# A change to a kernel

A Trainium2 kernel in Tile. Each change is traced through the code before it is run; then its result is given, and at the end why.

## The inputs

From the reference program:

~~~python
D_MODEL = 1024
BATCH = 1
SEQ = 512
DEPTH = 2
GRID_W = 64
CTX_LEN = 256
N_EVEN = (DEPTH + 1) // 2
N_ODD = DEPTH // 2
N_SUB = 3
D_FF = 2816
HEAD_DIM = 64
NA_HEADS = 12
NA_WIN_ROWS = 8
NA_WIN_COLS = 16
NA_QCOL_BLOCK = 16
NA_KCOL_BLOCK = 32
NA_W = NA_HEADS * HEAD_DIM
FNET_GROUPS = 4
FNET_GROUP_DIM = 64
FNET_W = FNET_GROUPS * FNET_GROUP_DIM
IN_EVEN = 3 * NA_W + FNET_W
MIX_EVEN = NA_W + FNET_W
GQA_Q_HEADS = 8
GQA_KV_HEADS = 2
GQA_Q_W = GQA_Q_HEADS * HEAD_DIM
GQA_KV_W = GQA_KV_HEADS * HEAD_DIM
SGU_GROUPS = 4
SGU_CHUNK = 128
SGU_GROUP_DIM = 128
SGU_W = SGU_GROUPS * SGU_GROUP_DIM
IN_ODD = GQA_Q_W + 2 * GQA_KV_W + 2 * SGU_W
MIX_ODD = GQA_Q_W + SGU_W
Q_BLOCK = 128
ROPE_THETA = 10000.0
EPS = 1e-6
NEG_INF = -1e30
kernel_name = "hybrid_natten_fnet_gqa_sgu_macaron_dit"
_drawn_inputs = setup_inputs
def setup_inputs(seed: int = 0) -> dict:
    key = jax.random.key(seed)
    ks = jax.random.split(key, 20)
    D = D_MODEL
    def nrm(k, shape, scale):
        return jax.random.normal(k, shape, jnp.float32) * scale
    return {
        "x": nrm(ks[0], (BATCH, SEQ, D), 1.0),
        "c": nrm(ks[1], (BATCH, D), 1.0),
        "ctx": nrm(ks[2], (BATCH, CTX_LEN, D), 1.0),
        "c_ctx": nrm(ks[3], (D,), 1.0),
        "norm_g": 1.0 + nrm(ks[4], (DEPTH, N_SUB, D), 0.02),
        "w_mod": nrm(ks[5], (DEPTH, D, N_SUB * 3 * D), 0.5 * D ** -0.5),
        "b_mod": nrm(ks[6], (DEPTH, N_SUB * 3 * D), 0.02),
        "ffn_w_gu": nrm(ks[7], (DEPTH, 2, D, 2 * D_FF), D ** -0.5),
        "ffn_w_down": nrm(ks[8], (DEPTH, 2, D_FF, D), D_FF ** -0.5),
        "w_in_ab": nrm(ks[9], (N_EVEN, D, IN_EVEN), D ** -0.5),
        "w_out_ab": nrm(ks[10], (N_EVEN, MIX_EVEN, D), MIX_EVEN ** -0.5),
        "qk_g_a": 1.0 + nrm(ks[11], (N_EVEN, 2, HEAD_DIM), 0.02),
        "rpb_a": nrm(ks[12], (N_EVEN, NA_HEADS, 2 * NA_WIN_ROWS - 1, 2 * NA_WIN_COLS - 1), 0.05),
        "w_in_cd": nrm(ks[13], (N_ODD, D, IN_ODD), D ** -0.5),
        "w_out_cd": nrm(ks[14], (N_ODD, MIX_ODD, D), MIX_ODD ** -0.5),
        "qk_g_d": 1.0 + nrm(ks[15], (N_ODD, 2, HEAD_DIM), 0.02),
        "v_g_c": 1.0 + nrm(ks[16], (N_ODD, SGU_W), 0.02),
        "w_s_c": nrm(ks[17], (N_ODD, SGU_GROUPS, SGU_CHUNK, SGU_CHUNK), SGU_CHUNK ** -0.5),
        "b_s_c": 1.0 + nrm(ks[18], (N_ODD, SGU_GROUPS, SGU_CHUNK), 0.02),
    }
def setup_inputs(seed=0):
    import zlib
    import numpy as np
    out = dict(_drawn_inputs(seed))
    spreads = {}
    factors = {'ctx': 2.768,
     'norm_g': 6.658,
     'qk_g_a': 8.0,
     'rpb_a': 26.195,
     'qk_g_d': 23.169,
     'v_g_c': 37.985,
     'b_s_c': 40.829}
    for name, (base, spread) in spreads.items():
        noise = np.random.default_rng([zlib.crc32(name.encode()), seed]).standard_normal(out[name].shape)
        drawn = base * np.exp(spread * noise) if base else spread * noise
        out[name] = __import__('jax').numpy.asarray(drawn.astype(out[name].dtype))
    for name, factor in factors.items():
        out[name] = (out[name] * factor).astype(out[name].dtype)
    return out
~~~

## The kernel

This version passes the check below. Parts that the changes do not touch are left out, as marked.

~~~python
import math
from itertools import count, cycle
from contextlib import ExitStack, contextmanager, nullcontext
import concourse.bass as bass
import concourse.tile as tile
from concourse import mybir
from concourse._compat import with_exitstack
from concourse.masks import make_identity
F32 = mybir.dt.float32
F32R = mybir.dt.float32r
I32 = mybir.dt.int32
BF16 = mybir.dt.bfloat16
AF = mybir.ActivationFunctionType
ALU = mybir.AluOpType
AX = mybir.AxisListType
PSUM = bass.MemoryType.PSUM
DRAM = bass.MemoryType.DRAM
P = 128
D = 1024
KT = D // P
S = 512
CTX = 256
T = S + CTX
NTT = T // P
CHUNKS = ((4, 3, 3, 3, 3, 2, 2, 2), (3, 3, 3, 3, 3, 3, 2, 2))
NACT = 3
NSLOT = 6
NWM = 2
W0, W1 = 3, 1
L0, L1 = 1, 3
TAIL = 2
LC = (0, 1)
SHE = 1.1
NRI = 8
PV = 2
EV = 3
SHO = 0.45
NDIRECT = (5, 3, 3, 3)
HD = 64
EPS = 1e-6
NA = 768
KEY0 = (0, 64, 192, 256)
LAT = (0, S)
CT = (S, CTX)
LA, LB = (0, 256), (256, 256)
@with_exitstack
def hybrid_backbone_kernel(ctx: ExitStack, tc: tile.TileContext, A: dict, out: bass.AP):
    nc = tc.nc
    V, ACT, PE, POOL = nc.vector, nc.scalar, nc.tensor, nc.gpsimd
    const = ctx.enter_context(tc.tile_pool(name="const", bufs=1))
    big = ctx.enter_context(tc.tile_pool(name="big", bufs=1))
    sm = ctx.enter_context(tc.tile_pool(name="sm", bufs=2))
    wraw = ctx.enter_context(tc.tile_pool(name="wraw", bufs=2))
    dram = ctx.enter_context(tc.tile_pool(name="dram", bufs=1, space=DRAM))
    def opened(name, **kw):
        es = ExitStack()
        return es.enter_context(tc.tile_pool(name=name, bufs=1, reuse_waits="tile", **kw)), es.close
    psum = {"a": ctx.enter_context(tc.tile_pool(name="psa", bufs=1, space=PSUM)), "n": 0}
    def set_psum(name, kind):
        if psum.get("kind") != kind:
            if "close" in psum:
                psum["close"]()
            psum["kind"] = kind
            psum["b"], psum["close"] = opened(name, space=PSUM)
    def bank(part=None):
        if part is None:
            psum["n"] += 1
            part = psum["n"] % 2
        if psum["kind"] == "single" and part:
            return psum["b"].tile([P, 512], F32, tag="pb", name="pb", bufs=4)
        return psum["a"].tile([P, 512], F32, tag="ps", name="ps", bufs=4)
    def bank2():
        return psum["b"].tile([P, 1024], F32, tag="pp", name="pp", bufs=2)
    ident = const.tile([P, P], F32, name="ident")
    make_identity(nc, ident)
    ones = const.tile([P, P], F32, name="ones")
    POOL.memset(ones, 1.0)
    ng = const.tile([P, 6, KT], F32, name="ng")
    bmod = const.tile([P, 2, 72], F32, name="bmod")
    mod = const.tile([P, 2, 2, 72], F32, name="mod")
    gsc = const.tile([P, 2, 6, KT], F32, name="gsc")
    hgt = const.tile([P, 2, 6, KT], F32, name="hgt")
    hh = big.tile([P, KT, T], F32R, tag="hh", name="hh")
    hl = big.tile([P, KT, T], F32R, tag="hl", name="hl")
    st = {"x": big.tile([P, KT, T], F32, tag="x", name="x")}
    def load_constants(pool, l, shape):
        name = ("ab", "cd")[l]
        g = pool.tile([P, 2], F32, name="gq")
        nc.sync.dma_start(g, A["gqk_" + name])
        V.tensor_scalar(g[:, 0:1], g[:, 0:1], -HD ** -0.5, None, ALU.mult)
        res = [g]
        for a, sh in (("sel_", [P] + shape), ("bsel_", [32 + shape[1], shape[0], P])):
            o = pool.tile(sh, F32R, name=a + name)
            nc.gpsimd.dma_start(o, A[a + name])
            res.append(o)
        return res
    def vec_index(col0):
        return 1 if col0 >= S else 0
    pending = []
    down_last, act_last = [], []
    def pump(n=1):
        for _ in range(n):
            if pending:
                try:
                    next(pending[0])
                except StopIteration:
                    pending.pop(0)
    def drain():
        while pending:
            pump()
    def load_silc(tiles, d0, n):
        for v, t in enumerate(tiles):
            nc.sync.dma_start(t, A["cb"][:, v, d0:d0 + n])
            ACT.activation(t, t, AF.Silu)
        return tiles
    def mod_row(w, junk, silc, vecs, outs, behind=()):
        for v in vecs:
            with issue_after(behind):
                V.tensor_tensor_reduce(junk, w, silc[v], 1.0, 0.0, ALU.mult, ALU.add, outs[v])
    def mod_finish(l, s, kind, vecs, k0=0, k1=8):
        m0 = s * 24 + kind * 8
        for v in vecs:
            md = mod[:, l, v, m0 + k0:m0 + k1]
            V.tensor_tensor(md, md, bmod[:, l, m0 + k0:m0 + k1], op=ALU.add)
            if kind == 1:
                V.scalar_tensor_tensor(gsc[:, v, l * 3 + s, k0:k1], md, 1.0, ng[:, l * 3 + s, k0:k1], ALU.add, ALU.mult)
            if kind == 2:
                V.tensor_scalar(hgt[:, v, l * 3 + s, k0:k1], md, 0.5 if s != 1 else 1.0, None, ALU.mult)
    def job_tiles(fp, kind):
        if kind == 0:
            return [fp.tile([P, 512], F32, tag="silc%d" % v, name="silc", bufs=1) for v in range(2)]
        return fp.tile([P, 512], F32, tag="wm", name="wm", bufs=NWM)
    def mod_jobs(items):
        jobs = []
        for hf in range(2):
            for n, (l, s, kind, vecs) in enumerate(items):
                for kt in range(8):
                    def job(fp, state, behind, l=l, s=s, kind=kind, vecs=vecs, kt=kt, hf=hf, n=n):
                        if n == 0 and kt == 0:
                            state["silc"] = load_silc(job_tiles(fp, 0), hf * 512, 512)
                        if kt == 0 and hf == 1:
                            state["part"] = sm.tile([P, 2, 8], F32, tag="mpart", name="mpart")
# ... lines 143 to 145 left out
                        junk = fp.tile([P, 512], BF16, tag="junk", name="junk", bufs=1)
# ... lines 147 to 155 left out
    def sqrt_table():
        d = sm.tile([P, 1], F32, tag="warm", name="warm")
        tc.keep_in_program_order(ACT.activation(d, ones[:, 0:1], AF.Sqrt))
    def rsqrt_sqrt(y, v, pool, shape, tag):
        t = pool.tile(shape, F32, tag=tag, name=tag)
        ACT.activation(y, v, AF.Sqrt)
        V.reciprocal(y, y)
        V.tensor_tensor(t, y, y, op=ALU.mult)
        V.tensor_tensor(t, t, v, op=ALU.mult)
        V.tensor_scalar(t, t, -0.5, 1.5, ALU.mult, ALU.add)
        V.tensor_tensor(y, y, t, op=ALU.mult)
    def rsqrt_newton(y, v, pool, shape, tag):
        t = pool.tile(shape, F32, tag=tag, name=tag)
        V.tensor_scalar(y.bitcast(I32), v.bitcast(I32), -0.5, float(0x5F3759DF), ALU.mult, ALU.add)
        for _ in range(3):
            V.scalar_tensor_tensor(t, y, -0.5, y, ALU.mult, ALU.mult)
            V.tensor_tensor(t, t, v, op=ALU.mult)
            V.scalar_tensor_tensor(y, t, 1.5, y, ALU.add, ALU.mult)
    class Norm:
        def __init__(self, c0, n, l, s, newton=False, room=None, tail=0):
            self.tail = tail
            self.c0, self.n, self.l, self.s, self.newton = c0, n, l, s, newton
            self.room = room or (lambda: sm.tile([P, 512], F32, tag="t2", name="t2"))
            self.acc = sm.tile([P, 512], F32, tag="nacc", name="nacc", bufs=2)
        def add(self, kt):
            xs = st["x"][:, kt, self.c0:self.c0 + self.n]
            if kt == 0:
                self.terms = [self.acc]
                ACT.activation(self.acc[:, :self.n], xs, AF.Square)
            else:
                sq = self.room()
                ACT.activation(sq[:, :self.n], xs, AF.Square)
                if kt >= KT - self.tail:
                    self.terms.append(sq)
                    return
                V.tensor_tensor(self.acc[:, :self.n], self.acc[:, :self.n], sq[:, :self.n], op=ALU.add)
        def sums(self):
# ... lines 193 to 198 left out
            ms = sm.tile([P, 4], F32, tag="ms", name="ms")
            V.tensor_scalar(ms[:, :nt], ps[:, :nt], 1.0 / D, EPS, ALU.mult, ALU.add)
            y = sm.tile([P, 4], F32, tag="ry", name="ry")
            (rsqrt_newton if self.newton else rsqrt_sqrt)(y[:, :nt], ms[:, :nt], sm, [P, nt], "rt")
            self.dg = sm.tile([P, 512], F32, tag="nacc", name="dg", bufs=2)
            V.tensor_tensor(self.dg[:, :self.n].rearrange("p (a b) -> p a b", a=nt), ident[:, None, :].broadcast_to([P, nt, P]),
                            y[:, :nt, None].broadcast_to([P, nt, P]), op=ALU.mult)
        def spread(self):
            self.rb = bank(vec_index(self.c0))
            with issue_after(down_last):
                PE.matmul(self.rb[:, :self.n], ones, self.dg[:, :self.n], start=True, stop=True)
        def tile(self, kt):
            c0, n, l, s = self.c0, self.n, self.l, self.s
            v = vec_index(c0)
            t = sm.tile([P, 512], F32, tag="t2", name="t2")
            V.scalar_tensor_tensor(t[:, :n], st["x"][:, kt, c0:c0 + n], gsc[:, v, l * 3 + s, kt:kt + 1], self.rb[:, :n], ALU.mult, ALU.mult)
            sh = mod[:, l, v, s * 24 + kt:s * 24 + kt + 1]
            hi = hh[:, kt, c0:c0 + n]
            ACT.activation(hi, t[:, :n], AF.Identity, bias=sh)
            V.scalar_tensor_tensor(hl[:, kt, c0:c0 + n], t[:, :n], sh, hi, ALU.add, ALU.subtract)
        def steps(self, w0=1, w1=2):
            for _ in range(w0):
                yield
            self.sums()
            for _ in range(w1):
                yield
            self.spread()
            for kt in range(KT):
                self.tile(kt)
    def wsplit(pool, r, bufs, tag="w", eng=V):
        n = r.shape[-1]
        h = pool.tile([P, n], F32R, tag=tag + "h", name="wh", bufs=bufs)
        lo = pool.tile([P, n], F32R, tag=tag + "l", name="wl", bufs=bufs)
        ACT.copy(h, r)
        eng.tensor_tensor(lo, r, h, op=ALU.subtract)
        return h, lo
    def wload(src, n=2048, parts=2):
        r = wraw.tile([P, 2048], F32, tag="wr", name="wr")
        nc.sync.dma_start(r[:, :n], src)
        return [r[:, i * n // parts:(i + 1) * n // parts] for i in range(parts)]
    def by_k(w, k=KT):
        h, lo = (a.rearrange("p (k c) -> p k c", k=k) for a in w)
        return [(h[:, i], lo[:, i]) for i in range(k)]
    def mm3(o, wh, wl, rh, rl, start, stop, again=False):
        PE.matmul(o, wh, rh, start=start, stop=False, skip_group_check=again)
        PE.matmul(o, wh, rl, start=False, stop=False, skip_group_check=again)
        return PE.matmul(o, wl, rh, start=False, stop=stop, skip_group_check=again)
    def issue_after(ins):
        return tc.issue_after(ins[0].ins) if ins else nullcontext()
    def mmh(o, w, kt, cs, c0, n, start, stop):
        return mm3(o, w[kt][0][:, cs], w[kt][1][:, cs], hh[:, kt, c0:c0 + n], hl[:, kt, c0:c0 + n], start, stop)
    def residual(ps_ap, dt, c0, n, l, s):
        xs = st["x"][:, dt, c0:c0 + n]
        return V.scalar_tensor_tensor(xs, ps_ap, hgt[:, vec_index(c0), l * 3 + s, dt:dt + 1], xs, ALU.mult, ALU.add)
    def fill(w, src, eng=V, behind=()):
        h, lo = w
        n = src.shape[-1]
        with issue_after(behind):
            ACT.copy(h[:, :n], src)
        eng.tensor_tensor(lo[:, :n], src, h[:, :n], op=ALU.subtract)
        return w
    LEAD = V
    def lead_ffn(fi):
        lp, close = opened("lead%d" % fi, side="right")
        wide = [[lp.tile([P, 1536], F32R, tag="%s%d" % (q, a), name="lead" + q) for q in "hl"] for a in range(4)]
        ws = [[tuple(w[:, i * 512:(i + 1) * 512] for w in wide[a]) for a in range(4)] for i in range(3)]
        def load():
            for i in range(3):
                for w, a in zip(ws[i], wload(A["wgl"][fi, i], 2048, 4)):
                    fill(w, a, LEAD, act_last)
                yield
        return ws, close, load(), lp
    def lead_mixer(src, name):
        lp, close = opened(name, side="right")
        ws = [[lp.tile([P, 1024], F32R, tag=q, name="lead" + q, bufs=3) for q in "hl"] for _ in src]
        def load():
            r = None
            for w, (a, i) in zip(ws, src):
                if i == 0:
                    r = wload(a, 1024 * (a.shape[-1] // 1024), a.shape[-1] // 1024)
                fill(w, r[i], LEAD, act_last)
                if i == 1 or len(r) == 1:
                    yield
            rest.extend(r[src[-1][1] + 1:])
        rest = []
        return [by_k(w) for w in ws], close, load(), rest
    def ffn(l, f, with_ctx, jobs=(), next_sub=None, opening=False, lead_in=None, lead_out=None):
        s = 0 if f == 0 else 2
        fi = l * 2 + f
# ... lines 288 to 291 left out
        TOP, BOT = slice(0, 4), slice(4, 8)
# ... lines 293 to 296 left out
        with tc.tile_pool(name=f"ffn{fi}", bufs=1, reuse_waits="tile") as fp:
            def slot():
                return (fp.tile([P, 512], F32R, tag="wh", name="wh", bufs=nslot), fp.tile([P, 512], F32R, tag="wl", name="wl", bufs=nslot))
            def open_t():
                pool_t[:] = opened("t%d" % fi, side="right")
            def tt(dt=F32R):
                return pool_t[0].tile([P, 4 * nh], dt, tag="tt", name="tt", bufs=8)
            def lead_slots():
                ws = [slot() for _ in range(nslot)]
                parts = []
                for _ in range(4):
                    t = tt()
                    parts += [t[:, i * 512:(i + 1) * 512] for i in range(3)]
                ws += [(parts[2 * i], parts[2 * i + 1]) for i in range(12 - nslot)]
                return [ws[4 * i:4 * i + 4] for i in range(3)]
            def sg_tile():
                return fp.tile([P, T], F32, tag="sg", name="sg", bufs=1)
            def s3_tile():
                return fp.tile([P, 512], F32, tag="s3", name="s3", bufs=1)
            def put(src):
                return fill(slot(), src)
            def k4(w):
                return [tuple(a.rearrange("p (k c) -> p k c", k=4)[:, i] for a in w) for i in range(4)]
            def lead_k(w):
                return [tuple(tuple(a[:, (kt % 2) * 256 + j * P:(kt % 2) * 256 + j * P + P] for a in w[kt // 2]) for j in range(2)) for kt in range(KT)]
            def act_tiles():
                return [fp.tile([P, T], F32R, tag="a" + q, name="a" + q, bufs=NACT) for q in "hl"]
            def finish(act, sg, q):
                act_last[:] = [ACT.copy(act[0][:, q], sg[:, q])]
                V.tensor_tensor(act[1][:, q], sg[:, q], act[0][:, q], op=ALU.subtract)
            def activate(act, c0, g, u):
                n = g.shape[-1]
                sg = sg_tile()
                ACT.activation(sg[:, :n], g, AF.Silu)
                V.tensor_tensor(sg[:, :n], sg[:, :n], u, op=ALU.mult)
                ACT.copy(act[0][:, c0:c0 + n], sg[:, :n])
                V.tensor_tensor(act[1][:, c0:c0 + n], sg[:, :n], act[0][:, c0:c0 + n], op=ALU.subtract)
            def mmg(o, w, kt, c0, n, start, stop):
                return mm3(o, w[0], w[1], hh[:, kt, c0:c0 + n], hl[:, kt, c0:c0 + n], start, stop)
            def gate_up(n):
                if n == S:
                    return [bank(), bank()]
                b = bank()
                return [b[:, :CTX], b[:, CTX:]]
            def gu(ft):
# ... lines 342 to 355 left out
                return act
            def lead(ws, each=None):
                acts = acts0
                streams = (LAT, CT) if opening else (CT, LAT) if with_ctx else (LA, LB)
# ... lines 360 to 378 left out
            def combos(i):
                if opening:
                    t = [tt() for _ in range(2)]
                else:
                    t = [pool_t[0].tile([P, 1536], F32R, tag="%s%d" % (q, i), name="tt")[:, :4 * nh] for q in "hl"]
# ... lines 384 to 387 left out
                for k in range(4):
                    o = sm.tile([P, 512], F32, tag=("nacc", "t2")[k % 2], name="tsum", bufs=2)[:, :nh]
# ... lines 390 to 394 left out
            def gu_w(ft):
# ... lines 396 to 405 left out
                s3 = put(f3)
                w12 = put(a12)
                w22 = put(a22)
                def product(o, w, bh, bl, first=True):
                    with issue_after(pe_last):
                        for k, wk in enumerate(k4(w)):
                            r = mm3(o, wk[0], wk[1], bh[:, k], bl[:, k], first and k == 0, k == 3, not first)
                    pe_last[:] = [r]
                    tick()
                def tmp(tag):
                    return sm.tile([P, 512], F32, tag=tag, name="u", bufs=2)[:, :nh]
                ox, oc, oa = (bank()[:, :nh] for _ in range(3))
                sg = sg_tile()
                def keep(tag, o):
                    t = tmp(tag)
                    ACT.copy(t, o)
                    return t
                product(ox, w11, hh[:, TOP, H1], hl[:, TOP, H1])
# ... lines 424 to 444 left out
            if opening:
                open_t()
                rows = [tt(F32) for _ in range(4)]
                ws = lead_slots()
                acts0 = [act_tiles() for _ in range(3)]
                queue = start_up(rows, ws, lead_k, fill, lead)
            else:
                acts0 = [act_tiles() for _ in range(3)]
                pool_t[:] = [lead_in[3] if len(lead_in) > 3 else lead_in[2], lead_in[1]]
                queue = lead([lead_k(w) for w in lead_in[0]])
            ndirect = NDIRECT[fi]
            ft = 3
            state = {}
            def some_jobs(n):
                for _ in range(n):
                    if jobs:
                        jobs.pop(0)(fp, state, dve_last)
            rate = len(jobs) / (7 * (20 - ndirect) + 16 * (len(CHUNKS[fi > 0]) - 1))
            due = [0.0]
            def tick():
                due[0] += rate
                while due[0] >= 1:
                    some_jobs(1)
                    due[0] -= 1
            for ci, nf in enumerate(CHUNKS[fi > 0]):
                while len(queue) < nf:
                    queue.append((gu if ft < ndirect else gu_w)(ft))
                    ft += 1
                    if opening and ft == ndirect:
                        for i in range(4):
                            combos(i)
                acts, queue = queue[:nf], queue[nf:]
                last = ci == len(CHUNKS[fi > 0]) - 1
                norms = {}
                if last:
                    some_jobs(len(jobs))
                if last and next_sub is not None:
                    sqrt_table()
                    sq = cycle([sg_tile()[:, :512], s3_tile()] + job_tiles(fp, 0) + [job_tiles(fp, 1) for _ in range(NWM)])
                    norms = {vec_index(q[0]): Norm(*q, *next_sub, room=lambda: next(sq), tail=TAIL) for q in (LAT, CT)}
                    pool_t[1]()
                    lead_next = lead_out()
                def down(dt, w, c0, n):
                    po = bank()
                    for i in range(nf):
                        cs = slice(i * P, i * P + P)
                        with issue_after(pe_last if i == 0 else ()):
                            down_last[:] = [mm3(po[:, :n], w[0][:, cs], w[1][:, cs], acts[i][0][:, c0:c0 + n], acts[i][1][:, c0:c0 + n], i == 0, i == nf - 1)]
                    dve_last[:] = [residual(po[:, :n], dt, c0, n, l, s)]
                    pump()
                    tick()
                    if norms:
                        nm = norms[vec_index(c0)]
                        nm.add(dt)
                        if dt == KT - 1:
                            pending.append(nm.steps(L0, L1) if c0 == 0 else nm.steps(W0, W1))
                    elif last:
                        nc.sync.dma_start(out[:, dt], st["x"][:, dt, :S])
                ws = []
                order = [(b, q) for b in range(KT) for q in (LAT, CT)]
                if last:
                    order = [(b, q) for q in (CT, LAT) for b in range(KT)]
                for b, q in order:
                    if q is CT and not with_ctx:
                        continue
                    if b == len(ws):
                        for r in wload(A["wdn%d_%d" % (min(fi, 1), ci)][max(fi - 1, 0), b // 4], 512 * nf, 4 if nf > 2 else 2):
                            w = put(r)
                            ws += [w] if nf > 2 else [[a[:, i * 256:(i + 1) * 256] for a in w] for i in range(2)]
                    down(b, ws[b], *q)
                    if norms and q is CT and b >= 4:
                        next(lead_next[2], None)
            if not norms:
                pool_t[1]()
                return None
# ... lines 520 to 522 left out
    def start_up(tiles, slots, lead_k, fill, lead):
# ... lines 524 to 528 left out
        nc.sync.dma_start(bmod, A["bmod"])
        nl = Norm(*LAT, 0, 0, True)
        nctx = Norm(*CT, 0, 0, True)
        def row(kind, kt, w):
            m = kind * 8 + kt
            nc.sync.dma_start(w, A["wmod"][0, m])
            mod_row(w, junk, silc, LC, [mod[:, 0, v, m:m + 1] for v in LC])
        def two_rows(i):
            if i % 3 == 2:
                return [t[:, :D] for t in tiles[:2]]
            r = wraw.tile([P, 2048], F32, tag="wr", name="wr")
            return [r[:, :D], r[:, D:]]
        def part(kt):
            for kind, w in zip((1, 0), two_rows(kt)):
                row(kind, kt, w)
                mod_finish(0, 0, kind, (0,), kt, kt + 1)
            ws = [next(room) for _ in range(3)]
            for i, w in enumerate(ws):
                nc.sync.dma_start(w, A["wgl"][0, i, :, kt * 256:(kt + 1) * 256])
            return ws
        parts = [part(0)]
        with tc.high_priority():
# ... lines 551 to 555 left out
        def each(kt):
            ws = parts.pop()
            if kt < KT - 1:
                parts.append(part(kt + 1))
            if kt < 4:
                for k in (2 * kt, 2 * kt + 1):
                    nc.sync.dma_start(x[:, k, S:], A["xT"][:, k, S:])
                    nctx.add(k)
            nl.tile(kt)
            for i in range(3):
                fill([a[:, (kt % 2) * 256:(kt % 2) * 256 + 256] for a in slots[i][kt // 2]], ws[i])
            if kt == 4:
                nctx.sums()
                nctx.spread()
            if kt == KT - 1:
                for k in range(KT):
# ... lines 572 to 574 left out
                    nctx.tile(k)
# ... lines 576 to 580 left out
    FULL = slice(0, P)
    def head_rms(rooms, q, sel, width, rows, first, last):
        for (c0, w), f, e in zip((LAT, CT), first, last):
            if c0 + w > width:
                continue
            o = rows[:sel.shape[-1], c0:c0 + w]
            sq, sh, sl = next(rooms)
            ACT.activation(sq[:, :w], q[:, c0:c0 + w], AF.Square)
            V.tensor_copy(sh[:, :w], sq[:, :w])
            V.tensor_tensor(sl[:, :w], sq[:, :w], sh[:, :w], op=ALU.subtract)
            yield 0
            PE.matmul(o, sel, sh[:, :w], start=f, stop=False)
            PE.matmul(o, sel, sl[:, :w], start=False, stop=e)
    def rows_inverse(ap, nrow, nrow_c, e, rows, rr):
        parts = []
        used = 0
        for c0, w, n in ((0, S, nrow), (S, CTX, nrow_c)):
            parts.append((c0, w, n, used, used + n * w // e))
            used += n * w // e
        rs = ap.tile([nrow, T], F32, tag="rows", name="rows", bufs=1)
        v = ap.tile([used, e], F32, tag="cv", name="cv", bufs=1)
        if nrow_c < nrow:
            POOL.memset(rs[:, S:], 0.0)
        for c0, w, n, p0, p1 in parts:
            V.tensor_scalar(rs[:n, c0:c0 + w], rows[:n, c0:c0 + w], 1.0 / HD, EPS, ALU.mult, ALU.add)
            nc.sync.dma_start(v[p0:p1], rs[:n, c0:c0 + w].rearrange("r (i e) -> r i e", e=e))
        y = ap.tile([used, e], F32, tag="cy", name="cy", bufs=1)
        rsqrt_newton(y, v, ap, [used, e], "ct")
        for c0, w, n, p0, p1 in parts:
# ... lines 610 to 612 left out
    def rows_tile(ap, nrow, **kw):
        rr = ap.tile([32 + nrow, T], F32R, name="rr", **kw)
        POOL.memset(rr.bitcast(F32), 0.0)
        return rr
    def transpose(o, p, n):
        for c in range(n):
            PE.transpose(out=o[:, c * P:(c + 1) * P], in_=p[:, c * P:(c + 1) * P], identity=ident)
    flip = [0]
    def evac(o, i):
        flip[0] ^= 1
        if flip[0]:
            ACT.copy(o, i)
        else:
            V.tensor_copy(o, i)
# ... lines 627 to 637 left out
        for _ in filler:
            pass
    def out_proj(att, wname, l, with_ctx, next_sub, close, fi):
# ... lines 641 to 647 left out
        ws, close_lead, load, lp = lead_ffn(fi)
        streams = (CT, LAT) if with_ctx else (LA, LB)
        lag = 3
        order = []
# ... lines 652 to 657 left out
        with tc.tile_pool(name="outp%d" % l, bufs=1, reuse_waits="tile") as op:
            blocks = []
            norms = [Norm(*q, *next_sub, room=lambda: op.tile([P, 512], F32, tag="sq", name="sq", bufs=4), tail=TAIL) for q in streams]
# ... lines 661 to 677 left out
    def mixer_even(lead_in):
        xd = dram.tile([P, KT, T], F32, name="xd")
        if True:
            att = [None] * KT
            mix = []
            def k3(dt):
                return mix[0].tile([P, T], dt, tag="k3", name="k3", bufs=15)
            ip, close_in = opened("in0")
            if True:
                gqs, sel, bsel = load_constants(ip, 0, [2, 4])
                def split(r, k=KT, eng=V):
                    return by_k(wsplit(ip, r, 3, eng=eng), k)
                def raw():
                    return ip.tile([P, T], F32, tag="qraw", name="qraw", bufs=3)
# ... lines 692 to 718 left out
                rooms = ([sm.tile([P, 512], F32, tag="nacc", name="sq", bufs=2)] + [ip.tile([P, 512], F32R, tag=q, name=q, bufs=1) for q in ("sqh", "sql")] for _ in count())
# ... lines 720 to 755 left out
                vx = big.tile([P, KT, T], F32, tag="x", name="vx")
                v = [vx[:, i] for i in range(KT)] + [ip.tile([P, NA], F32, name="v8")]
# ... lines 758 to 779 left out
                def fourier():
                    cs_h, cs_l = wsplit(ip, wload(A["dft_c"], 256, 1)[0], 1, tag="dft")
                    fw = wload(A["wf_ab"])
                    for g in range(2):
# ... lines 784 to 818 left out
                        evac(att[6 + g], pf[:, :T])
                def beside(main, side):
                    for cost in main:
                        next(side, None)
                        yield cost
                    yield from side
                def filler():
                    for t in range(2, 6):
                        yield from beside(qk_proj(t), qk_norm(t - 1))
                    yield from beside(fourier(), qk_norm(5))
                fill = filler()
                bias = ip.tile([P, 7, 256], F32, name="bias")
                POOL.memset(bias[:, 3], 0.0)
                def attention():
                    units = [(t, j) for t in range(6) for j in range(5)]
                    keep = {}
                    def keys(a, j):
                        local = ((0, 1), (6, 7), (7, 8), (2, 3))[j]
                        return local + (4, 5) if a == 0 else (4, 5) + local
# ... lines 838 to 855 left out
                    def soften(t, j, a, ps):
                        s = sm.tile([P, 512], F32, tag=("t2", "nacc")[a], name="s", bufs=2)
                        mx = ip.tile([P, 2], F32, tag="mx", name="mx", bufs=4)
                        sums = ip.tile([P, 2], F32, tag="sums", name="sums", bufs=4)
# ... lines 860 to 867 left out
                        else:
                            V.tensor_reduce(mx, ps.rearrange("p (a b) -> p a b", a=2), AX.X, ALU.min)
                            for i in range(2):
                                sl = slice(i * 256, i * 256 + 256)
                                ACT.activation(s[:, sl], ps[:, sl], AF.Exp, bias=mx[:, i:i + 1], scale=-1.0, accum_out=sums[:, i:i + 1])
                            V.reciprocal(sums, sums)
                            for i in range(2):
                                sl = slice(i * 256, i * 256 + 256)
                                V.tensor_scalar(s[:, sl], s[:, sl], sums[:, i:i + 1], None, ALU.mult)
                        keep[t, j, a] = s
                    def stage_t(u):
                        ps = bank()
                        transpose(ps, keep[u], 4)
                        pt = ip.tile([P, 4, P], F32, tag="pt", name="pt", bufs=3)
                        t, j, a = u
                        if (t * 10 + j * 2 + a) % EV == 0:
                            V.tensor_copy(pt, ps.rearrange("p (a b) -> p a b", a=4))
                        else:
                            ACT.copy(pt, ps.rearrange("p (a b) -> p a b", a=4))
                        keep[u] = pt
                    def stage_p(t, j):
                        pts = [keep.pop((t, j, a)) for a in range(2)]
                        last = []
                        vc = [slice((2 * t + a) * HD, (2 * t + a) * HD + HD) for a in range(2)]
                        if j == 0:
                            keep["po"] = bank()
                            att[t] = k3(F32)
                        if j < 4:
                            po = keep["po"]
                            for c, a in ((c, a) for c in range(4) for a in (1, 0)):
                                with issue_after(last):
                                    last[:] = [PE.matmul(po[a * HD:a * HD + HD, j * P:(j + 1) * P], v[keys(a, j)[c]][:, vc[a]], pts[a][:, c], start=j == 0 and c == 0, stop=j == 3 and c == 3)]
                            if j == 3:
                                evac(att[t][:, :S], po)
                            return
                        po = bank()
                        for i, c, a in ((i, c, a) for i in range(2) for c in range(2) for a in (1, 0)):
                            with issue_after(last):
                                last[:] = [PE.matmul(po[a * HD:a * HD + HD, i * P:(i + 1) * P], v[4 + c][:, vc[a]], pts[a][:, 2 * i + c], start=i == 0 and c == 0, stop=i == 1 and c == 1)]
                        evac(att[t][:, S:], po[:, :CTX])
                    nu = len(units)
                    for i in range(nu + 1):
                        if i < nu:
                            while units[i][0] not in qk:
                                next(fill)
                            stage_s(*units[i])
# ... lines 914 to 922 left out
            xn = big.tile([P, KT, T], F32, tag="x", name="xn")
# ... lines 924 to 926 left out
            def close():
                close_in()
                mix[1]()
            return out_proj(att, "wout_ab", 0, True, (0, 2), close, 1)
    def mixer_odd(lead_in):
        if True:
            att = [None] * KT
            mix = []
            def k2(dt):
                return mix[0].tile([P, S], dt, tag="k2", name="k2", bufs=16)
            ip, close_in = opened("in1")
            if True:
                gqs, sel, bsel = load_constants(ip, 1, [5, 10])
                rot = ip.tile([P, P], F32R, name="rot")
                nc.gpsimd.dma_start(rot, A["rot"])
                def split(r, k=KT, eng=V):
                    return by_k(wsplit(ip, r, 3, eng=eng), k)
                blocks = lead_in[0]
                qw = [None] + lead_in[3]
                raws = [ip.tile([P, T], F32, tag="raw", name="raw", bufs=2) for _ in range(2)]
                for c0, n, nb in (CT + (2,), LAT + (3,)):
                    if n == S:
                        drain()
                    b2 = bank2()
                    outs = [b2[:, :512], b2[:, 512:]] + [bank()] * (nb - 2)
                    for kt in range(KT):
                        for w, o in zip(blocks, outs):
                            down_last[:] = [mmh(o[:, :n], w, kt, FULL, c0, n, kt == 0, kt == KT - 1)]
                        pump()
                    if n == S:
                        drain()
                        lead_in[1]()
                        mix[:] = opened("mix1", side="right")
                        raws += [k2(F32) for _ in range(4)]
                    for q, o in zip(raws, outs):
                        ACT.copy(q[:, c0:c0 + n], o[:, :n])
                rows = bank2()
                rooms = ((ip.tile([P, 512], F32, tag="pt1", name="sq", bufs=4), ip.tile([P, 512], F32R, tag=q, name="sqh", bufs=1),
                          sm.tile([P, 512], F32R, tag="nacc", name="sql", bufs=2)) for q in cycle(("sqh", "sql")))
                for _ in head_rms(rooms, raws[0], sel[:, 0], T, rows, (True, True), (False, True)):
                    pass
                for _ in head_rms(rooms, raws[2], sel[:, 1], S, rows, (False, False), (False, False)):
                    pass
                for i in range(3):
                    w = split(qw[1] if i == 0 else qw[i - 1])
                    if i == 0:
                        qw = wload(A["wqkv_cd"][1])
                    o = bank()
                    for kt in range(KT):
                        mmh(o, w, kt, FULL, 0, S, kt == 0, kt == KT - 1)
                    ACT.copy(raws[3 + i], o)
                    for _ in head_rms(rooms, raws[3 + i], sel[:, 2 + i], S, rows, (False, False), (i == 2, False)):
                        pass
                val = ip.tile([P, NTT, P], F32, name="val")
                tv = bank2()
                transpose(tv, raws[1], 6)
                evac(val, tv[:, :T].rearrange("p (a b) -> p a b", a=6))
                ktile, qt = raws[0], raws[2:]
                trig = [ip.tile([P, S], F32, tag="pt1", name="trig", bufs=4) for _ in range(2)]
                for i in range(2):
                    nc.sync.dma_start(trig[i], A["trig"][:, i])
                vg = ip.tile([P, 512], F32, name="vg")
                nc.sync.dma_start(vg, A["vg"])
                bs = ip.tile([P, 4, P], F32, name="bs")
                nc.sync.dma_start(bs, A["bs"])
                wsT = ip.tile([P, 4, P], F32, name="wsT")
                nc.sync.dma_start(wsT, A["ws"])
                fin = []
                def qk_norm():
# ... lines 996 to 999 left out
                    for i, q in enumerate([ktile] + qt):
# ... lines 1001 to 1006 left out
                        th = ip.tile([P, S], F32R, tag="sqh", name="sqh", bufs=1)
                        tl = ip.tile([P, S], F32R, tag="sql", name="sql", bufs=1)
                        ACT.copy(th, q[:, :S])
                        V.tensor_tensor(tl, q[:, :S], th, op=ALU.subtract)
                        yield
# ... lines 1012 to 1014 left out
                        t2 = sm.tile([P, S], F32, tag="nacc", name="nacc", bufs=2)
# ... lines 1016 to 1018 left out
                        if i == 0:
                            qh, ql = ip.tile([P, T], F32R, name="kh"), ip.tile([P, T], F32R, name="kl")
                        else:
                            qh, ql = k2(F32R), k2(F32R)
                        ACT.copy(qh, q[:, :w])
                        V.tensor_tensor(ql, q[:, :w], qh, op=ALU.subtract)
                        fin.append((qh, ql))
                        yield
                def sgu(g, tails):
                    ru, rs = wload(A["wus_cd"][g])
                    wu = split(ru)
                    pu = bank()
# ... lines 1031 to 1034 left out
                    u = sm.tile([P, S], F32, tag="t2", name="u")
                    ACT.activation(u, pu, AF.Gelu_apprx_tanh)
                    ws = split(rs)
                    psv = bank()
                    for kt in range(KT):
                        mmh(psv, ws, kt, FULL, 0, S, kt == 0, kt == KT - 1)
                        if kt % 2:
                            yield 1.28
                    sv = sm.tile([P, S], F32, tag="t2", name="sv")
# ... lines 1044 to 1046 left out
                def sgu_tail(g, sv, u):
# ... lines 1048 to 1051 left out
                    vt = sm.tile([P, 512], F32, tag="nacc", name="vt", bufs=2).rearrange("p (a b) -> p a b", a=4)
                    ss = ip.tile([P, 4], F32, tag="ss", name="ss", bufs=2)
# ... lines 1054 to 1056 left out
                    y = ip.tile([P, 4], F32, tag="sy", name="sy", bufs=2)
                    rsqrt_newton(y, ss, ip, [P, 4], "st")
                    vn = sm.tile([P, 512], F32, tag="nacc", name="vn", bufs=2).rearrange("p (a b) -> p a b", a=4)
# ... lines 1060 to 1066 left out
                    m = sm.tile([P, 512], F32, tag="nacc", name="m", bufs=2).rearrange("p (a b) -> p a b", a=4)
# ... lines 1068 to 1071 left out
                def step(gens):
                    if gens:
                        try:
                            next(gens[0])
                        except StopIteration:
                            gens.pop(0)
                def sgu_all(gs, tails):
                    for g in gs:
                        for cost in sgu(g, tails):
                            step(tails)
                            yield cost
                def attention():
# ... lines 1084 to 1086 left out
                    def stage_s(t, j):
# ... lines 1088 to 1096 left out
                        for a, b in enumerate(bs):
                            mx = ip.tile([P, 1], F32, tag="mx", name="mx", bufs=4)
                            V.tensor_reduce(mx, b[:, :T], AX.X, ALU.min)
                            s = ip.tile([P, T], F32, tag=("s1", "raw")[a], name="s1", bufs=2)
                            sums = ip.tile([P, 1], F32, tag="sums", name="sums", bufs=4)
# ... lines 1102 to 1105 left out
                    def stage_t(u):
# ... lines 1107 to 1110 left out
                        pt = ip.tile([P, 4, P], F32, tag="pt1", name="pt1", bufs=4)
# ... lines 1112 to 1117 left out
                        if a == 1:
                            pc1 = ip.tile([P, 4, P], F32, tag="pc1", name="pc1", bufs=2)
# ... lines 1120 to 1122 left out
                    def stage_p(t, j):
                        pts = [keep.pop((t, j, a)) for a in range(2)]
                        if j == 0:
                            keep[t] = bank()
                        last = []
                        for c, a in ((c, a) for c in range(6) for a in (1, 0)):
                            with issue_after(last):
                                last[:] = [PE.matmul(keep[t][a * HD:a * HD + HD, j * P:(j + 1) * P], val[:, c, a * HD:a * HD + HD], pts[a][c], start=j == 0 and c == 0, stop=j == 3 and c == 5)]
                        if j == 3:
                            att[t] = k2(F32)
                            evac(att[t], keep.pop(t))
# ... lines 1134 to 1150 left out
                def filler():
                    yield from sgu_all((2, 3), tails)
                    while tails:
                        step(tails)
                        yield 0.5
                weave(attention(), filler(), SHO)
            def close():
                close_in()
                mix[1]()
            return out_proj(att, "wout_cd", 1, False, (1, 2), close, 3)
    def closing(w=None):
        if w:
            w[1]()
        if "close" in psum:
            psum["close"]()
    def lead_even():
        set_psum("pm0", "pairs")
        return lead_mixer([(A["wqk_ab"][0], 0), (A["wqk_ab"][0], 1), (A["wqk_ab"][1][:, :1024], 0)], "leadm0")
    def lead_odd():
        set_psum("pm1", "pairs")
        return lead_mixer([(A["wqkv_cd"][2], 0), (A["wqkv_cd"][2], 1), (A["wqkv_cd"][0], 0)], "leadm1")
# ... lines 1172 to 1176 left out
    ffn(1, 1, False, lead_in=w)
# ... lines 1178 to 1180 left out
    def c(a):
        return np.ascontiguousarray(a)
    def lat(a):
        return a.reshape(8, 8, 8, -1).transpose(1, 0, 2, 3).reshape(512, -1)
    def blocks(w, n):
        k, m = w.shape
        return c(w.reshape(k // 128, 128, m // n, n).transpose(2, 1, 0, 3).reshape(m // n, 128, -1))
    def pairs(b):
        m, p, n = b.shape
        return c(b.reshape(m // 2, 2, p, n).transpose(0, 2, 1, 3).reshape(m // 2, p, 2 * n))
# ... lines 1191 to 1204 left out
        for k, nf in enumerate(chunks):
# ... lines 1206 to 1241 left out
    cs = np.zeros((128, 256))
# ... lines 1243 to 1255 left out
    order = [h for t in range(4) for h in (t, t + 4)]
# ... lines 1257 to 1288 left out
def kernel(**inputs):
# ... lines 1290 to 1294 left out
    aps = {k[3:]: nc.dram_tensor(k, a.shape, mybir.dt.from_np(a.dtype), kind="ExternalInput").ap() for k, a in arrays.items()}
    out = nc.dram_tensor("out_x", (128, 8, 512), F32, kind="ExternalOutput").ap()
# ... lines 1297 to 1303 left out
~~~

## The check

Each version is built for the chip and then run in the instruction-level simulator with its race detector on. The run must end, and the outputs must be finite and agree with the reference within bounds. A version can fail by a data race, a semaphore race, a deadlock, NaN or inf, wrong values, a read of memory that it has not written, or a refusal by the build. The simulator fills memory that was never written with NaN and refuses most reads of bytes that still belong to an earlier tile. Tile gives a tile its slot at its first write; tiles of one tag take their slots in the order in which the code first writes them, while other ready work may be reordered; a deadlock over slots is found when the kernel is built.

## Change 1, to the kernel above

~~~diff
--- before.py
+++ after.py
@@ -22,12 +22,13 @@
 CTX = 256
 T = S + CTX
 NTT = T // P
-CHUNKS = ((4, 3, 3, 3, 3, 2, 2, 2), (3, 3, 3, 3, 3, 3, 2, 2))
+CHUNKS = ((4, 3, 3, 2, 2, 2, 3, 3), (2, 2, 3, 3, 3, 3, 3, 3))
 NACT = 3
 NSLOT = 6
 NWM = 2
 W0, W1 = 3, 1
 L0, L1 = 1, 3
+M0, M1 = 2, 3
 TAIL = 2
 LC = (0, 1)
 SHE = 1.1
@@ -487,9 +488,8 @@
                 def down(dt, w, c0, n):
                     po = bank()
                     for i in range(nf):
-                        cs = slice(i * P, i * P + P)
                         with issue_after(pe_last if i == 0 else ()):
-                            down_last[:] = [mm3(po[:, :n], w[0][:, cs], w[1][:, cs], acts[i][0][:, c0:c0 + n], acts[i][1][:, c0:c0 + n], i == 0, i == nf - 1)]
+                            down_last[:] = [mm3(po[:, :n], *w[i], acts[i][0][:, c0:c0 + n], acts[i][1][:, c0:c0 + n], i == 0, i == nf - 1)]
                     dve_last[:] = [residual(po[:, :n], dt, c0, n, l, s)]
                     pump()
                     tick()
@@ -497,22 +497,21 @@
                         nm = norms[vec_index(c0)]
                         nm.add(dt)
                         if dt == KT - 1:
-                            pending.append(nm.steps(L0, L1) if c0 == 0 else nm.steps(W0, W1))
+                            pending.append(nm.steps(M0, M1) if order[0][1] is LAT else nm.steps(L0, L1) if c0 == 0 else nm.steps(W0, W1))
                     elif last:
                         nc.sync.dma_start(out[:, dt], st["x"][:, dt, :S])
                 ws = []
                 order = [(b, q) for b in range(KT) for q in (LAT, CT)]
                 if last:
-                    order = [(b, q) for q in (CT, LAT) for b in range(KT)]
+                    order = [(b, q) for q in ((LAT, CT) if fi == 2 else (CT, LAT)) for b in range(KT)]
                 for b, q in order:
                     if q is CT and not with_ctx:
                         continue
                     if b == len(ws):
-                        for r in wload(A["wdn%d_%d" % (min(fi, 1), ci)][max(fi - 1, 0), b // 4], 512 * nf, 4 if nf > 2 else 2):
-                            w = put(r)
-                            ws += [w] if nf > 2 else [[a[:, i * 256:(i + 1) * 256] for a in w] for i in range(2)]
+                        w = [tuple(a[:, i * P:i * P + P] for a in p) for p in map(put, wload(A["wdn%d_%d" % (min(fi, 1), ci)][max(fi - 1, 0), b // 4], 512 * nf, nf)) for i in range(4)]
+                        ws += [w[i * nf:(i + 1) * nf] for i in range(4)]
                     down(b, ws[b], *q)
-                    if norms and q is CT and b >= 4:
+                    if norms and q is order[0][1] and b >= 4:
                         next(lead_next[2], None)
             if not norms:
                 pool_t[1]()
@@ -944,22 +943,23 @@
                 blocks = lead_in[0]
                 qw = [None] + lead_in[3]
                 raws = [ip.tile([P, T], F32, tag="raw", name="raw", bufs=2) for _ in range(2)]
-                for c0, n, nb in (CT + (2,), LAT + (3,)):
-                    if n == S:
-                        drain()
+                for c0, n, nb in (LAT + (3,), CT + (2,)):
+                    while len(pending) > (n == S):
+                        pump()
                     b2 = bank2()
                     outs = [b2[:, :512], b2[:, 512:]] + [bank()] * (nb - 2)
                     for kt in range(KT):
                         for w, o in zip(blocks, outs):
                             down_last[:] = [mmh(o[:, :n], w, kt, FULL, c0, n, kt == 0, kt == KT - 1)]
                         pump()
-                    if n == S:
-                        drain()
-                        lead_in[1]()
-                        mix[:] = opened("mix1", side="right")
-                        raws += [k2(F32) for _ in range(4)]
                     for q, o in zip(raws, outs):
                         ACT.copy(q[:, c0:c0 + n], o[:, :n])
+                    query = outs[2] if n == S else query
+                drain()
+                lead_in[1]()
+                mix[:] = opened("mix1", side="right")
+                raws += [k2(F32) for _ in range(4)]
+                ACT.copy(raws[2], query)
                 rows = bank2()
                 rooms = ((ip.tile([P, 512], F32, tag="pt1", name="sq", bufs=4), ip.tile([P, 512], F32R, tag=q, name="sqh", bufs=1),
                           sm.tile([P, 512], F32R, tag="nacc", name="sql", bufs=2)) for q in cycle(("sqh", "sql")))
~~~

### Trace

1. The hunks in order.
- `CHUNKS`: new chunk sizes, both summing to 22 (4+3+3+2+2+2+3+3; 2+2+3·6); the last chunk now has nf = 3; for fi > 0 the first has nf = 2. Touches tags "ah"/"al" (`NACT` = 3), "wh"/"wl" (`nslot`), "wr".
- `M0, M1 = 2, 3`: new yield counts for `nm.steps`.
- `down`: weights come as `*w[i]`, [P,128] pairs.
- `pending.append`: `steps(M0, M1)` when `order[0][1] is LAT`.
- `order`: LAT before CT in the last chunk when fi == 2.
- Weight load: `wload(..., 512 * nf, nf)`, nf slots of 512, cut in 128-column pieces.
- `next(lead_next[2])` moves to the first stream of `order`.
- `mixer_odd`: LAT before CT; `outs[2]` ("ps" bank) kept as `query` and copied after `drain()`.

2. Does the new cut give each dt the same columns? Before, for nf = 3, the 1536 columns went into 4 parts of 384; dt took columns dt·384 + i·128. Now `w[m]` is column m·128 of the load, m = 0..4nf−1, and `ws` takes `w[i*nf:(i+1)*nf]`: dt j, piece i is column (3j+i)·128, which matches. For nf = 2: w has 8 pieces, dt j gets (2j+i)·128 = j·256 + i·128, as the old halves gave. For nf = 4: four parts of 512, one dt each. The host layout in `_layout` is left out; its printed loop `for k, nf in enumerate(chunks)` follows the chunk tuples.

3. Weight slots in the last chunk. There `order` runs all eight b for one stream, then again for the second, and `b == len(ws)` loads only on the first pass. Every weight tile stays live until the second pass. Each load takes nf slots; two loads take 2·3 = 6. `NSLOT = 6`; the line setting `nslot` is left out. With the old cut nf = 3 would have taken 8 tiles, which the new cut avoids. Six tiles in six slots: the load at b = 0 needs slots last read by this chunk's `gu_w` products, and the load at b = 4 takes three more, none read later by this chunk. The count is exact with no spare, and it fits if `nslot` is 6.

4. Activation tiles for fi > 0. `lead` returns 3 acts, ft = 3. ci = 0 takes 2, one stays. ci = 1 makes one (ft 3): live are act 2 and act 3, the slots of acts 0 and 1 freed by chunk 0. ci = 2 makes three, with all earlier ones consumed by chunk 1's `down`. At most 3 are live, equal to `NACT`. Totals: 3 + 1 + 3·6 = 22. For fi = 0: 4, 7, 10, 12, 14, 16, 19, 22; the first chunk of 4 is unchanged, and `combos` still fires at ft = 5 inside ci = 1 (ft 4, 5, 6).

5. `sq = cycle([sg_tile()[:, :512], s3_tile()] + job_tiles(fp, 0) + ...)` is made after the chunk's `gu_w` calls are traced, so these six tiles follow their tags' last writers. `add` uses rooms for kt = 1..7; with `TAIL = 2`, kt 6 and 7 stay in `terms` until `sums`. For fi = 2, LAT takes rooms 0..5, 0: kt 6 is room 5, kt 7 is room 0. CT's kt = 1 takes room 1, kt = 6 takes room 0. Is LAT's `sums` traced before that overwrite? `steps(2, 3)` is appended after LAT dt 7. CT dt 0 pumps yield one, dt 1 yield two, dt 2 runs `sums` and yields. Room 5 is rewritten at CT kt 5, room 0 at kt 6; both come later than dt 2. Closed by the `pump()` at CT dt 2, which runs LAT's `sums` before `nm.add` at dt 5 and 6.

6. Tag "nacc", 2 slots, fi = 2. The dict creates acc for LAT, then CT. First writes now come: LAT acc (kt 0), CT acc (CT dt 0), LAT `dg` (in `sums`, CT dt 2), CT `dg` later. LAT `dg` needs LAT acc released, which its own `sums` does; CT `dg` needs CT acc released likewise or LAT `dg` read by `spread`. LAT continues: yields at CT dt 3, dt 4; at dt 5 `spread` and all eight `tile` run and the generator pops. `tile` reads `st["x"][:, kt, 0:512]`, finished by LAT's residuals, and writes `hh`/`hl` columns 0:512, whose gate/up readers are all traced earlier. CT's `steps(2, 3)` is appended at dt 7 and is the only entry of `pending`. For fi = 0 the last order starts with CT and the L/W counts hold; for fi = 1, 3 `norms` depends on `next_sub`, and in a non-last chunk it is empty, so `order[0][1] is LAT` is not reached.

7. `lead_next[2]` for `lead_odd`: sources (…[2],0), (…[2],1), (…[0],0); the generator yields after the second, and on the next call fills the third and extends `rest`. Four `next` calls at LAT b = 4..7 exhaust it. The "wr" tile holding `rest[0]` stays live until `split(qw[1])` in `mixer_odd`; both `wdn` loads (b = 0, b = 4) precede it, since the load sits before `down` and `next`. The sequence of "wr" allocations equals the old one with CT first.

8. `mixer_odd`, LAT trip: `len(pending) > True` is 1 > 1, false. LAT's `hh` is written already (step 6). Pumps over kt: 0, 1 yield; 2 runs CT `sums`; 3, 4 yield; 5 runs `spread` and `tile`, popping. CT trip: `len(pending) > False` is 0 > 0; CT's `hh[:, :, 512:768]` is written before the matmuls read it. `zip(raws, outs)` has two raws, so it copies `outs[0:2]` on both trips, filling all 768 columns. `query = outs[2] if n == S else query` is bound on the first trip.

9. PSUM, kind "pairs": `bank()` gives "ps" (4 slots), `bank2()` "pp" (2 slots). `[bank()] * (nb - 2)` calls `bank()` even on the CT trip; that tile is never written and takes no slot. `query` holds one "ps" slot across the CT trip. Others: CT `sums` bank and `rb`, each released by its own readers, none of which depends on `query`'s copy. "pp": LAT b2 and CT b2, two slots; `rows = bank2()` reuses LAT's after its copies. The CT halves `o[:, :256]` lie in separate banks, each group with its own `start`.

10. `ACT.copy(raws[2], query)`: [P,512] fp32 from PSUM into a "k2" tile, legal for ScalarE. `mix1` opens on the right after `lead_in[1]()` closes the lead pool, whose last readers are the CT matmuls, traced before; `reuse_waits="tile"` is set by `opened`. raws[2] is still the first "k2" write. No pool grows.

11. Weighing: no fault follows from the printed lines. The riskiest points are six live weight tiles against `nslot` (step 3), closed by `NSLOT = 6`, and `query` held across the CT trip, closed by the 4 "ps" slots. A slot deadlock is the main residual risk. The version is expected to pass.

Verdict before the run: it passes the check (chance of passing: 77 in 100).

### Result

The version passed the check. It also gave the right result on a Trainium2 chip.

## Why change 1 passed

A near version deadlocked:

~~~text
DeadlockException: Deadlock detected!
Tile wh_5593 (needed by I-5595, InstTensorCopy from kernel.py::258) is waiting for a slot of tag 'wh' (without tag= or offset=, a tile's tag is its name) of pool 'ffn0' (bufs=6); all of that tag's slots are held by wh_5516, wh_5520, wh_5524, wh_5528, wh_5585, wh_5589.
Tile wr_6120 (needed by I-6121, InstDMACopy from kernel.py::238) is waiting for a slot of tag 'wr' (without tag= or offset=, a tile's tag is its name) of pool 'wraw' (bufs=2); all of that tag's slots are held by wr_5583, wr_6048.
If the tiles on a line above must be live at the same time, raise bufs= for their tag or give some of them another tag.
[cut]
~~~

From that version to this one:

~~~diff
--- before.py
+++ after.py
@@ -489,7 +489,6 @@
                     po = bank()
                     for i in range(nf):
-                        cs = slice(i * P, i * P + P)
                         with issue_after(pe_last if i == 0 else ()):
-                            down_last[:] = [mm3(po[:, :n], w[0][:, cs], w[1][:, cs], acts[i][0][:, c0:c0 + n], acts[i][1][:, c0:c0 + n], i == 0, i == nf - 1)]
+                            down_last[:] = [mm3(po[:, :n], *w[i], acts[i][0][:, c0:c0 + n], acts[i][1][:, c0:c0 + n], i == 0, i == nf - 1)]
                     dve_last[:] = [residual(po[:, :n], dt, c0, n, l, s)]
                     pump()
@@ -510,7 +509,6 @@
                         continue
                     if b == len(ws):
-                        for r in wload(A["wdn%d_%d" % (min(fi, 1), ci)][max(fi - 1, 0), b // 4], 512 * nf, 4 if nf > 2 else 2):
-                            w = put(r)
-                            ws += [w] if nf > 2 else [[a[:, i * 256:(i + 1) * 256] for a in w] for i in range(2)]
+                        w = [tuple(a[:, i * P:i * P + P] for a in p) for p in map(put, wload(A["wdn%d_%d" % (min(fi, 1), ci)][max(fi - 1, 0), b // 4], 512 * nf, nf)) for i in range(4)]
+                        ws += [w[i * nf:(i + 1) * nf] for i in range(4)]
                     down(b, ws[b], *q)
                     if norms and q is order[0][1] and b >= 4:
~~~

The easiest break was tag "wh" of pool 'ffn0' in the last chunk, which now has nf = 3. There `order` runs all eight b for one stream and then for the other, while `b == len(ws)` loads only on the first pass, so every weight tile stays live into the second pass. The rule comes from the code and the message: tiles of one tag that are live together must not exceed its bufs, here 6.

The near version kept `wload(..., 512 * nf, 4 if nf > 2 else 2)`: 4 tiles per load, 2 loads, 8 tiles for 6 slots. The message fits that count. Six tiles hold the slots, `wh_5516` to `wh_5528` likely from the load at b = 0, `wh_5585` and `wh_5589` from the load at b = 4, and `wh_5593`, the seventh, waits. The first four are freed only by the second stream, whose `po` tiles, all of tag "ps", are first written after that of `down` at b = 6, which needs the seventh. The 'wr' line likely follows, with `wr_5583` held by the stalled `put`.

This version calls `wload(..., 512 * nf, nf)`: 3 tiles per load, 6 in all, an exact fit. In the starting kernel the old cut was safe because both last chunks had nf = 2, so 4 tiles.

The trace in hindsight. Step 3 decided it: 2·3 = 6 live weight tiles against 6 slots, and 8 under the old cut, which matches the near version's message. Step 3 left `nslot` open; the message gives bufs=6 for 'ffn0', and the pass settles the fit for the other three `ffn` calls and for `query` in "ps". Steps resting on left-out lines include 2 (`_layout`), 3 (`nslot`), 4 (acts made in `gu` and `gu_w`), 5 and 6 (the reads in `sums`), 9 (the bank taken in `sums`). The correct result settles the host layout of step 2.

To carry over. When chunk sizes change in a loop whose last chunk reads its loaded weight tiles in two passes, count the tiles per load times the loads held across both passes and compare that with the tag's bufs.
